# A change to a kernel

A Trainium2 kernel in raw Bass for eight cores. Each change is traced through the code before it is run; then its result is given, and at the end why.

## The inputs

From the reference program:

~~~python
D_MODEL = 1024
BATCH = 1
SEQ = 2048
DEPTH = 1
N_MEM = 256
GLA_HEADS = 4
GLA_DK = D_MODEL // 16
GLA_DV = D_MODEL // 8
GLA_RANK = 16
GLA_GATE_NORM = 16.0
GLA_CHUNK = 64
SB_HEADS = 4
SB_DH = D_MODEL // 16
SB_BLOCK = 128
SB_GROUPS = 8
MEM_HEADS = 4
MEM_DH = D_MODEL // 16
GLA_QK_W = GLA_HEADS * GLA_DK
GLA_V_W = GLA_HEADS * GLA_DV
SB_W = SB_HEADS * SB_DH
MEM_W = MEM_HEADS * MEM_DH
D_MIX = GLA_V_W + SB_W + MEM_W
SPLIT_NAMES = ("gla_q", "gla_k", "gla_v", "gla_gate", "gla_alpha",
               "sb_q", "sb_k", "sb_v", "sb_gate", "mem_q", "mem_gate")
SPLIT_SIZES = (GLA_QK_W, GLA_QK_W, GLA_V_W, GLA_V_W, GLA_RANK,
               SB_W, SB_W, SB_W, SB_W, MEM_W, MEM_W)
D_IN = 3088
ALPHA = (2.0 * DEPTH) ** 0.25
BETA = (8.0 * DEPTH) ** -0.25
LN_EPS = 1e-5
RMS_EPS = 1e-6
kernel_name = "gla_stickbreaking_memxattn_deepnorm_hybrid"
_drawn_inputs = setup_inputs
def setup_inputs(seed: int = 0) -> dict:
    key = jax.random.key(seed)
    ks = jax.random.split(key, 10)
    x = jax.random.normal(ks[0], (BATCH, SEQ, D_MODEL), jnp.float32)
    mem = jax.random.normal(ks[1], (BATCH, N_MEM, D_MODEL), jnp.float32)
    col_scale = np.full((D_IN,), D_MODEL ** -0.5, np.float32)
    off = 0
    for name, n in zip(SPLIT_NAMES, SPLIT_SIZES):
        if name in ("gla_v", "sb_v"):
            col_scale[off:off + n] *= BETA
        off += n
    w_in = jax.random.normal(ks[2], (DEPTH, D_MODEL, D_IN), jnp.float32) * jnp.asarray(col_scale)
    w_alpha2 = jax.random.normal(ks[3], (DEPTH, GLA_RANK, GLA_QK_W), jnp.float32) * GLA_RANK ** -0.5
    b_alpha = 0.1 * jax.random.normal(ks[4], (DEPTH, GLA_QK_W), jnp.float32)
    gla_norm_w = 1.0 + 0.02 * jax.random.normal(ks[5], (DEPTH, GLA_DV), jnp.float32)
    mkv_scale = np.concatenate([np.full((MEM_W,), D_MODEL ** -0.5, np.float32),
                                np.full((MEM_W,), D_MODEL ** -0.5 * BETA, np.float32)])
    w_mem_kv = jax.random.normal(ks[6], (DEPTH, D_MODEL, 2 * MEM_W), jnp.float32) * jnp.asarray(mkv_scale)
    w_out = jax.random.normal(ks[7], (DEPTH, D_MIX, D_MODEL), jnp.float32) * (D_MIX ** -0.5 * BETA)
    ln_g = 1.0 + 0.02 * jax.random.normal(ks[8], (DEPTH, D_MODEL), jnp.float32)
    ln_b = 0.02 * jax.random.normal(ks[9], (DEPTH, D_MODEL), jnp.float32)
    return {"x": x, "mem": mem, "w_in": w_in, "w_alpha2": w_alpha2, "b_alpha": b_alpha,
            "gla_norm_w": gla_norm_w, "w_mem_kv": w_mem_kv, "w_out": w_out,
            "ln_g": ln_g, "ln_b": ln_b}
def setup_inputs(seed=0):
    import zlib
    import numpy as np
    out = dict(_drawn_inputs(seed))
    spreads = {}
    factors = {'mem': 6.657,
     'b_alpha': 6.255,
     'gla_norm_w': 43.02,
     'w_mem_kv': 5.744,
     'ln_g': 8.984,
     'ln_b': 8.555}
    for name, (base, spread) in spreads.items():
        noise = np.random.default_rng([zlib.crc32(name.encode()), seed]).standard_normal(out[name].shape)
        drawn = base * np.exp(spread * noise) if base else spread * noise
        out[name] = __import__('jax').numpy.asarray(drawn.astype(out[name].dtype))
    for name, factor in factors.items():
        out[name] = (out[name] * factor).astype(out[name].dtype)
    return out
~~~

## The kernel

This version passes the check below. Parts that the changes do not touch are left out, as marked.

~~~python
import concourse.bass as bass
from concourse import mybir
from concourse.alu_op_type import AluOpType as ALU
from contextlib import ExitStack
F32 = mybir.dt.float32
F32R = mybir.dt.float32r
I32 = mybir.dt.int32
AX = mybir.AxisListType
ACT = mybir.ActivationFunctionType
CORES = 8
P = 128
T = 2048
D = 1024
KC = D // P
OWN = T // CORES
TILES = OWN // P
NPAIR = T // OWN
NPRE = NPAIR - 1
BANK = 512
N_MEM = 256
GLA_H, DK, DV, RANK = 4, 64, 128, 16
SB_H, DH = 4, 64
MEM_H = 4
PAIRS = GLA_H // 2
W = PAIRS * P
MB = N_MEM // P
HW = SB_H * DH
# ... lines 28 to 40 left out
XQ = 4
GATE_COLS = [GG, GG + 2 * P, SG, MG]
X_OWN = 2
HALF, LO_ROW, BIAS_ROW = P // 2, 2 * RANK, 3 * RANK
STACK = HALF + BIAS_ROW + 1
W_EARLY = (GLA_H, GLA_H + 1)
RAW = KC // 2 * VKA
def load_table(nc, table):
    nc.scalar.add_instruction(mybir.InstLoadActFuncSet(name=nc.get_next_instruction_name(), ins=[], outs=[],
# ... lines 50 to 56 stand in the diff
    MEM = 0
    unit_at = {name: n for n, name in enumerate(UNITS)}
    item_at = {name: n for n, name in enumerate(ITEMS)}
    place = {"ga": "x1", "gk": "va", "gq": "vb", "mq": "x1", "sq": "va", "gv0": "wk", "km": "vb", "vm": "x1", "wk": "wk"}
    reader = {"wk": "gv0", "mq": "ga", "sq": "gk", "km": "gq", "vm": "mq", "wvka0": "sq", "wvka1": "km", "next": "vm"}
    dram = {"mem": ins["memT"].rearrange("p k t -> p (k t)"), "next": ins["xT"][0].rearrange("p k t -> p (k t)"),
            "km": ins["w_mem"][0], "vm": ins["w_mem"][1], "wk": ins["w_k"]}
# ... lines 64 to 69 left out
    with ExitStack() as ctx:
        sb = lambda n, s, d=F32: ctx.enter_context(nc.sbuf_tensor(n, s, d))
        sem = lambda n: ctx.enter_context(nc.semaphore(n))
        ga_raw = sb("ga_raw", [P, KC * RANK + PAIRS])
        mem_words = [sb(f"mem_words_{part}", [P, MEM_H * OWN + 2 * N_MEM], F32R) for part in ("hi", "lo")]
# ... lines 75 to 81 left out
        w2 = sb("w2", [2 * RANK, GLA_H * DK])
        b2 = ga_raw[:, KC * RANK:]
        logit, soft = o_sb[:, 0:PAIRS, :], o_sb[:, PAIRS:2 * PAIRS, :]
# ... lines 85 to 99 left out
        x_loaded, x_rounded, x_split = [sem(f"own_x_loaded{q}") for q in range(XQ)], sem("own_x_rounded"), sem("own_x_split")
# ... lines 101 to 103 left out
        made = sem("constants_made")
# ... lines 105 to 108 left out
        logit_ready, logit_taken, abs_taken, soft_exp, log_done, la_done, summed = (sem(n) for n in (
            "own_logit_ready", "logit_taken", "abs_taken", "soft_exp", "log_done", "own_la_done", "summed"))
        g_copied, diffs, abs_done, fac_done, m_done = (sem(n) for n in (
# ... lines 112 to 158 left out
        def x_quarter(q, *xs):
            ks = slice(q * KC // XQ, (q + 1) * KC // XQ)
# ... lines 161 to 171 left out
        def _(sp):
            for q in range(XQ):
                sp.dma_start(quarter_raw(q), ins["x_gk"][q]).then_inc(x_loaded[q], 16)
            sp.dma_start(ga_raw[:, :], ins["w_ga"]).then_inc(ga_loaded, 16)
            sp.dma_start(w2[:, :], ins["w_alpha2"]).then_inc(dec_loaded, 16)
            for n in range(2):
                sp.dma_start(parts(f"gq{n}")[0], dram[f"gq{n}"]).then_inc(loaded[2] if n else gq0_loaded, 16)
            for n, name in list(enumerate(LOADS))[RS:]:
                if n == RS:
                    sp.wait_ge(x_split, XQ)
                    sp.wait_ge(*split_done(f"gk{XQ - 1}"))
                elif LOADS[n - RS] == "gq":
                    sp.wait_ge(*split_done("gq1"))
                elif LOADS[n - RS] != "gk":
                    sp.wait_ge(*split_done(LOADS[n - RS]))
                sp.dma_start(raw_of(n)[:, 0:dram[name].shape[-1]], dram[name]).then_inc(loaded[n % RS], 16)
        @block.gpsimd
        def _(pool):
            nc.gpsimd.memset(places("ga")[0][:, 0:KC * P].bitcast(F32), 0.0).then_inc(pads_set, 1)
            pool.wait_ge(pads_set, 1)
            for pad in mq_pad:
                for half in range(2):
                    rows = slice((1 - half) * DH, (2 - half) * DH)
                    nc.gpsimd.memset(pad[rows, half::2, :].bitcast(F32), 0.0).then_inc(pads_set, 1)
# ... lines 196 to 203 stand in the diff
                                    pattern=[[-1, P]], channel_multiplier=1).then_inc(made, 1)
            nc.gpsimd.memset(level_mask[:, :, :], 1.0).then_inc(mask_step, 1)
            nc.gpsimd.memset(spread, 0.0).then_inc(spread_set, 1)
            for l, c in enumerate(LEVELS):
                for n, (base, sign) in enumerate(((0, 1), (c - 1, -1))):
                    view = level_mask[:, l, :].rearrange("p (b r) -> p b r", r=c)
                    pool.wait_ge(mask_step, 1 + 2 * l + n)
                    nc.gpsimd.affine_select(out=view, in_=view, compare_op=ALU.is_ge, fill=0.0, base=base,
                                            pattern=[[-2 * c * sign, P // (2 * c)], [0, c]],
                                            channel_multiplier=sign).then_inc(mask_step, 1)
# ... lines 214 to 220 stand in the diff
            def round_item(name):
                if name == "ga":
                    act.wait_ge(pads_set, 1)
# ... lines 224 to 233 left out
                raw, hi, _ = parts(name)
                nc.scalar.activation(hi, raw, ACT.Copy).then_inc(rounded, 1)
            def take(name):
# ... lines 237 to 251 left out
                else:
                    to = q_both if name == "sq" else mq_pad[0]
                    for half in range(2):
                        rows = slice(half * DH, (half + 1) * DH)
# ... lines 256 to 265 left out
            def take_g(s):
                act.wait_ge(summed, PAIRS * (s + 1))
                nc.scalar.activation(fac[:, s, FROM_START, :].rearrange("p (a t) -> p a t", t=P),
                                     gsum[:, :, s * P:(s + 1) * P], ACT.Copy, scale=1.0 / GATE_NORM).then_inc(g_copied, 1)
# ... lines 270 to 288 left out
            def spread_queries(s, b):
# ... lines 290 to 294 left out
                for l, c in list(enumerate(LEVELS))[2 * b:2 * b + 2]:
                    for half in range(2):
                        rows = slice(half * DK, (half + 1) * DK)
# ... lines 298 to 347 left out
        def _(dve):
            def split_item(name):
                dve.wait_ge(rounded, item_at[name] + 1)
                raw, hi, lo = parts(name)
                nc.vector.tensor_tensor(lo, raw, hi.bitcast(F32), ALU.subtract).then_inc(split, 1)
            def take(name):
# ... lines 354 to 358 left out
                if name in ("sq", "mq"):
                    hi, lo = (q_both, q_both) if name == "sq" else mq_pad
                    for half in range(2):
                        rows = slice(half * DH, (half + 1) * DH)
# ... lines 363 to 374 left out
            def maxima(s):
# ... lines 376 to 379 left out
                nc.vector.tensor_scalar(top[:, s, :], top[:, s, :], -SCALE, None, ALU.mult).then_inc(top_done, 1)
            def take_memory(s):
# ... lines 382 to 385 left out
                nc.vector.tensor_tensor(mem_out[:, s, :].rearrange("p (h d) -> p h d", d=DH),
                                        mo_ps[:, s, :].rearrange("p (h d) -> p h d", d=DH),
                                        inverse[:, s, :].rearrange("p (h a) -> p h a", a=1).to_broadcast([P, MEM_H, DH]),
                                        ALU.mult).then_inc(mo_read, 1)
# ... lines 390 to 392 left out
            def multiply(s):
                dve.wait_ge(fac_done, s + 1)
                dve.wait_ge(*taken("gq"))
                for l, c in enumerate(LEVELS):
                    view = blocks(fac[:, s, l, :], c)
                    nc.vector.tensor_tensor(view, roles(s, c), view, ALU.mult)
                if s == 0:
                    nc.vector.tensor_tensor(fac[:, s, TO_END, :], qk[:, s, 0:W], fac[:, s, TO_END, :], ALU.mult)
                    nc.vector.tensor_copy(end_decay[:, :], fac[:, s, FROM_START, :].rearrange(
# ... lines 402 to 408 stand in the diff
                    if l:
                        dve.wait_ge(overlaid, s * (NL + 1) + l)
                    dve.wait_ge(*((lev_ready, 4 * s + l // 2 + 1) if l < NL else (kq_ready, s + 1)))
                    if l == NL:
                        ins_ = nc.vector.copy_predicated(
                            att[:, s], ident[:, :].bitcast(I32).rearrange("p (h t) -> p h t", h=1).to_broadcast([P, GLA_H, P]),
# ... lines 415 to 423 left out
            for q in range(XQ):
                dve.wait_ge(x_rounded, q + 1)
                (hi, lo), raw = x_quarter(q, x_hi, x_lo)
                nc.vector.tensor_tensor(lo, raw, hi.bitcast(F32), ALU.subtract).then_inc(x_split, 1)
# ... lines 428 to 440 left out
            nc.vector.scalar_tensor_tensor(soft[:, :, :], logit[:, :, :], 0.0, soft[:, :, :], ALU.min, ALU.subtract
                                           ).then_inc(la_done, 1)
            dve.wait_ge(la_done, 1)
            dve.wait_ge(unit_set, 1)
            for s in range(TILES):
                for a in range(PAIRS):
                    cols = slice(s * P, (s + 1) * P)
# ... lines 448 to 474 left out
        def _(pe):
            def run(name, *between):
# ... lines 477 to 497 left out
                elif name == "gk":
                    for q in range(XQ):
                        pe.wait_ge(x_split, q + 1)
# ... lines 501 to 536 left out
            def scores(s):
# ... lines 538 to 540 left out
                for h in range(MEM_H):
                    out_ = wide_ps[:, h // 2, h % 2 * N_MEM:(h % 2 + 1) * N_MEM]
                    q = [m[:, h, s * P:(s + 1) * P] for m in mq_pad]
                    for n, (a, b) in enumerate(three_passes(*q, km[0][:, h // 2, :], km[1][:, h // 2, :])):
                        last = nc.tensor.matmul(out_, a, b, start=(n == 0), stop=(n == 2))
# ... lines 546 to 552 stand in the diff
                last.then_inc(pt_ready, 1)
            def memory_output(s):
                pe.wait_ge(pt_done, s + 1)
# ... lines 556 to 573 left out
            def keys_queries(s):
                if s:
                    pe.wait_ge(overlaid, s * (NL + 1))
                for odd in range(2):
                    if odd:
                        pe.wait_ge(even_done, s + 1)
                    for h in range(odd, GLA_H, 2):
                        rows, a = head_rows(h), h // 2
                        last = nc.tensor.matmul(kq_ps[:, h * P:(h + 1) * P], qk[rows, s, a * P:(a + 1) * P],
# ... lines 583 to 589 stand in the diff
                last.then_inc(turned, 1)
            run("gk")
            run("ga")
# ... lines 593 to 606 left out
def stick_prefix(nc, ins, x_hi, x_lo, x_raw, wk, wvka, q_both, v_ps, kt_ps, ident, k_all, ga_all, o_sb, gate, w2_raw, w2, low_0, k_ps):
    NUNIT = NPAIR * SB_H
    SIG, PROD = 2, 3
# ... lines 610 to 615 left out
    with ExitStack() as ctx:
        sb = lambda n, s, d=F32: ctx.enter_context(nc.sbuf_tensor(n, s, d))
        ps = lambda n, s: ctx.enter_context(nc.psum_tensor(n, s, F32))
        sem = lambda n: ctx.enter_context(nc.semaphore(n))
# ... lines 620 to 625 left out
        wT = [sb(f"wT_{part}", [P, 2, 2, TILES, P], F32R) for part in ("hi", "lo")]
# ... lines 627 to 630 left out
        x_rounded, x_split = sem("pre_x_rounded"), sem("pre_x_split")
# ... lines 632 to 643 left out
        QUARTERS = SB_H
# ... lines 645 to 649 left out
        def quarter(j, h):
            ks = slice(h * KC // QUARTERS, (h + 1) * KC // QUARTERS)
# ... lines 652 to 685 left out
        def _(pool):
# ... lines 687 to 690 left out
            for n in range(SB_H):
                pool.wait_ge(sig_done, n + 1)
                for t in range(TILES):
                    for buf, fill in ((beta, 0.0), (keep, 1.0)):
                        part = buf[:, n % SIG, t, :]
# ... lines 696 to 700 left out
        def _(act):
            def round_x(j, h):
# ... lines 703 to 705 left out
                raw, hi, _ = quarter(j, h)
# ... lines 707 to 890 left out
        def _(pe):
# ... lines 892 to 958 left out
            def weighted_sum(n):
# ... lines 960 to 963 left out
                for i in range(2):
                    for part in range(2):
                        last = nc.tensor.matmul(ob[:, h, :], v_both[:, j % 2, i, h, :, :].rearrange("p b d -> p (b d)"),
# ... lines 967 to 969 left out
                                                skip_group_check=True)
# ... lines 971 to 985 left out
            for n in range(NUNIT):
# ... lines 987 to 996 left out
                if 1 <= j < LAST and h == 0:
                    pe.wait_ge(x_split, QUARTERS * j)
# ... lines 999 to 1006 left out
                run(todo, half, len(todo))
                if n:
# ... lines 1009 to 1015 stand in the diff
        sem = lambda n: ctx.enter_context(nc.semaphore(n))
        X_AT = lambda p: (NPRE + len(GATE_COLS) + 1 + p) % 2
        K_READ = 2 * D // (2 * HW)
        x_raw = [x_words[:, X_AT(n), 0:2 * D].rearrange("p (i d) -> p i d", d=D) for n in range(2)]
        own_hi, own_lo = x_hi[:, X_OWN], x_lo[:, X_OWN]
# ... lines 1021 to 1036 stand in the diff
        x_loaded = [sem(f"xn_loaded{s}") for s in range(2)]
        low_set, low_turned, low_rounded, low_copied, low_done = (sem(n) for n in (
            "low_set", "low_turned", "low_rounded", "low_copied", "low_done"))
        rounded_set, la_rounded, la_split = sem("rounded_set"), sem("la_rounded"), sem("la_split")
        logit_ready, abs_done, exp_done, ln_done, la_done = (sem(n) for n in (
            "logit_ready", "abs_done", "sp_exp_done", "ln_done", "la_done"))
# ... lines 1043 to 1049 stand in the diff
        v1_ready, v1_taken = sem("v1_ready"), sem("v1_taken")
        mem_turned, ahead_gated, ahead_rounded = (sem(n) for n in ("mem_turned", "ahead_gated", "ahead_rounded"))
        mem_ps = mt[:, 6:8, :].rearrange("p k c -> p (k c)").rearrange("p (a t) -> p a t", t=P)
        v1_ps = s_ps[:, :, :].rearrange("p a c -> p (a c)").rearrange("p (i c) -> p i c", i=TILES)
        block = ctx.enter_context(nc.Block())
        def low_columns(b):
            cols = slice((b - 1) * BANK, min(b * BANK, NPRE * OWN - BANK))
            return cols, mt[0:RANK].rearrange("p k c -> p (k c)")[:, cols]
        @block.sync
        def _(sp):
            for p in range(NPRE):
                if p >= 2:
                    sp.wait_ge(x_split, 2 * (p - 1))
                if p:
                    sp.dma_start(x_raw[p % 2], ins["x_pre"][p]).then_inc(x_loaded[p % 2], 16)
                with nc.allow_non_contiguous_dma(reason="128 weights, once"):
# ... lines 1066 to 1082 stand in the diff
                    pool.wait_ge(low_copied, b - 1)
                cols, _ = low_columns(b)
                nc.gpsimd.tensor_copy(low_t[HALF:HALF + RANK, cols], low_t[0:RANK, cols].bitcast(F32)).then_inc(low_copied, 1)
            pool.wait_ge(low_copied, KC // 2 - 1)
        @block.scalar
        def _(act):
            def softplus(p):
# ... lines 1090 to 1096 stand in the diff
                act.wait_ge(abs_done, p + 1)
                nc.scalar.activation(view, view, ACT.Exp, scale=-1.0).then_inc(exp_done, 1)
                act.wait_ge(exp_done, p + 1)
                nc.scalar.activation(view, view, ACT.Ln, bias=1.0).then_inc(ln_done, 1)
            def round_la(p):
                act.wait_ge(la_done, p + 1)
                if p >= 2:
                    act.wait_ge(cum_ready, 2 * (p - 1) + 1)
                nc.scalar.activation(la_parts[0][:, p % 2], la[:, p % 2], ACT.Copy).then_inc(la_rounded, 1)
            def decays(p, i):
                act.wait_ge(cum_ready, 2 * p + 2 - i)
                if p >= 2 and i:
                    act.wait_ge(kd_split, p - 1)
                nc.scalar.activation(dec[:, p % 2, i, :], cum[:, 0:W], ACT.Exp, scale=1.0 / GATE_NORM).then_inc(dec_done, 1)
            def round_kd(p):
                act.wait_ge(kd_done, p + 1)
                if p >= 2:
                    act.wait_ge(m_done, p - 1)
                nc.scalar.activation(kd_hi[:, p % 2], dec[:, p % 2], ACT.Copy).then_inc(kd_rounded, 1)
            def round_x(p, i):
                if i == 0:
                    act.wait_ge(x_loaded[p % 2], (p + 1) // 2 * 16)
                if p >= 2 and i == 0:
                    act.wait_ge(m_done, p - 1)
                nc.scalar.activation(x_hi[:, p % 2, i], x_raw[p % 2][:, i], ACT.Copy).then_inc(x_rounded, 1)
# ... lines 1122 to 1124 left out
            for b in range(1, KC // 2):
                act.wait_ge(low_turned, b)
                cols, turned = low_columns(b)
                nc.scalar.activation(low_t[0:RANK, cols], turned, ACT.Copy).then_inc(low_rounded, 1)
# ... lines 1129 to 1141 left out
            for p in range(1, NPRE):
# ... lines 1143 to 1151 left out
                if p + 3 < NPRE:
                    softplus(p + 3)
                if p == NPRE - 3:
# ... lines 1155 to 1167 stand in the diff
                dve.wait_ge(low_rounded, b)
                cols, turned = low_columns(b)
                nc.vector.tensor_tensor(low_t[LO_ROW:LO_ROW + RANK, cols], turned, low_t[0:RANK, cols].bitcast(F32), ALU.subtract
                                        ).then_inc(low_done, 1)
            def log_decay(p):
                dve.wait_ge(ln_done, p + 1)
                s = p % 2
                nc.vector.scalar_tensor_tensor(la[:, s].rearrange("p i c -> p (i c)"), logit[s][:, :], 0.0,
                                               soft[:, s].rearrange("p i c -> p (i c)"), ALU.min, ALU.subtract).then_inc(la_done, 1)
            def split_la(p):
                dve.wait_ge(la_rounded, p + 1)
                nc.vector.tensor_tensor(la_parts[1][:, p % 2], la[:, p % 2], la_parts[0][:, p % 2].bitcast(F32), ALU.subtract
                                        ).then_inc(la_split, 1)
            def decay_keys(p):
                dve.wait_ge(dec_done, 2 * p + 2)
                nc.vector.tensor_tensor(dec[:, p % 2], dec[:, p % 2], k_all[:, p], ALU.mult).then_inc(kd_done, 1)
# ... lines 1184 to 1187 left out
            def split_x(p, i):
                if p:
                    dve.wait_ge(x_rounded, 2 * (p - 1) + i + 1)
                nc.vector.tensor_tensor(x_lo[:, p % 2, i], x_raw[p % 2][:, i], x_hi[:, p % 2, i].bitcast(F32), ALU.subtract
                                        ).then_inc(x_split, 1)
            def gate_ahead(first, parts):
                view = gate[:, :, first:first + 2, :]
# ... lines 1195 to 1200 stand in the diff
            for b in range(1, KC // 2):
                split_low(b)
            dve.wait_ge(mem_turned, 1)
            gate_ahead(GLA_H + 2, mem_ps.rearrange("p (s c) t -> p s c t", s=TILES))
# ... lines 1205 to 1216 left out
            dve.wait_ge(v1_ready, 1)
            nc.vector.tensor_copy(gv[:, :, 2 * P:4 * P], v1_ps).then_inc(v1_taken, 1)
            log_decay(3)
            for p in range(1, NPRE):
# ... lines 1221 to 1228 left out
                if p + 3 < NPRE:
                    log_decay(p + 3)
                if p == NPRE - 3:
# ... lines 1232 to 1250 stand in the diff
                for n in range(4, 2 * NPRE):
                    cols, turned = low_columns(n // 4)
                    last = nc.tensor.transpose(turned[:, n % 4 * P:(n % 4 + 1) * P], ga_all[:, n // 2, n % 2, :], ident[:])
                    if n % 4 == 3 or n == 2 * NPRE - 1:
                        last.then_inc(low_turned, 1)
            def logits(p):
                if p >= 2:
                    pe.wait_ge(low_done, p // 2)
                    pe.wait_ge(low_copied, p // 2)
                    pe.wait_ge(la_done, p - 1)
# ... lines 1261 to 1266 left out
            def sums(p, i):
                pe.wait_ge(la_split, p + 1)
                if p == 0 and i:
                    pe.wait_ge(rounded_set, 2)
# ... lines 1271 to 1276 left out
                for n, (a, b) in enumerate(ops):
                    last = nc.tensor.matmul(cum[:, 0:W], a[:, :], b, start=(p == 0 and i == 1 and n == 0), stop=(n == len(ops) - 1),
                                            skip_group_check=True)
                last.then_inc(cum_ready, 1)
            def outer(p, i, ks):
                pe.wait_ge(x_split, 2 * p + i + 1)
                pe.wait_ge(kd_split, p + 1)
                for k in ks:
# ... lines 1285 to 1288 left out
                    cols = slice(k * P, (k + 1) * P)
                    ops = three_passes(x_hi[:, p % 2, i, cols], x_lo[:, p % 2, i, cols], kd_hi[:, p % 2, i, :], kd_lo[:, p % 2, i, :])
                    for n, (x, kd) in enumerate(ops):
# ... lines 1292 to 1298 stand in the diff
                    cols = slice(k * 2 * P, (k + 1) * 2 * P)
                    for n, (w, x) in enumerate(three_passes(wv1[0][:, cols], wv1[1][:, cols], own_hi[:, k], own_lo[:, k])):
                        last = nc.tensor.matmul(v1_ps[:, i, :], x[:, i * P:(i + 1) * P], w,
                                                start=(k == 0 and n == 0), stop=(k == KC - 1 and n == 2))
                if i and k == KC - 1:
                    last.then_inc(v1_ready, 1)
# ... lines 1305 to 1324 left out
            for p in range(1, NPRE):
# ... lines 1326 to 1331 left out
                    sums(p + 1, 0)
                outer(p, 0, range(first + KC // 2, KC))
# ... lines 1334 to 1351 stand in the diff
    g = fac[:, n, FROM_START, :]
    for l, c in enumerate(LEVELS):
        gm = g.rearrange("p (n h c) -> p n h c", h=2, c=c)[:, :, 0:1, c - 1:c].rearrange("p n a b -> p n (a b)")
        view = lambda ap: ap.rearrange("p (n c) -> p n c", c=2 * c)
        engine.tensor_tensor(view(fac[:, n, l, :]), view(g), gm.to_broadcast([P, W // (2 * c), 2 * c]), ALU.subtract)
# ... lines 1357 to 1363 stand in the diff
    EARLY = len(W_EARLY)
# ... lines 1365 to 1378 stand in the diff
        mixed = o_sb[:, :, :].rearrange("p h t -> p (h t)").rearrange("p (s c) -> p s c", s=TILES)
        eps = sb("eps", [P, 2])
        g_hi, g_lo = own_parts(x_hi), own_parts(x_lo)
# ... lines 1382 to 1384 left out
        y = x_own
# ... lines 1386 to 1391 left out
        w_rounded, w_split = sem("wo_rounded"), sem("wo_split")
# ... lines 1393 to 1400 left out
        HALVES = slice(0, D // 2), slice(D // 2, D)
        def split_weights(engine, k):
            hi, lo = w_parts(k)
# ... lines 1404 to 1407 left out
        def _(pool):
            pool.wait_ge(scaled, 1)
            nc.gpsimd.tensor_tensor(y[:, 0, :], y[:, 0, :], ln_c[:, :], ALU.add).then_inc(shifted, 1)
        @block.scalar
        def _(act):
            def round_w(first, end):
                for k in W_ORDER[first:end]:
                    nc.scalar.activation(w_parts(k)[0], w_raw[:, k, :], ACT.Copy).then_inc(w_rounded, 1)
            def root_mean_square(s):
# ... lines 1417 to 1422 left out
                nc.scalar.activation(rms[:, s, :], square_sum[:, s, :], ACT.Ln, bias=eps[:, 0:1], scale=1.0 / DV).then_inc(mean_ln, 1)
# ... lines 1424 to 1453 left out
        def _(dve):
# ... lines 1455 to 1493 left out
            def residual(s, c):
                dve.wait_ge(y_ready, 2 * s + c + 1)
                cols = HALVES[c]
# ... lines 1497 to 1528 left out
        def _(pe):
# ... lines 1530 to 1535 left out
            def attend(s):
                if s:
                    pe.wait_ge(st_done, 1)
                for h in (0, 2, 1, 3):
                    rows, a = head_rows(h), h // 2
# ... lines 1541 to 1554 left out
            def project(s, c, k):
                n = W_ORDER.index(k)
                if s == 0 and c == 0 and n >= EARLY:
                    pe.wait_ge(w_split, n - EARLY + 1)
# ... lines 1559 to 1577 left out
SHAPES = {
    "x_gk": (XQ, P, D), "xT": (NPRE, P, KC, OWN), "memT": (P, KC, N_MEM), "x_pre": (NPRE, P, 2, D), "x_own": (P, TILES, D),
    "w_own": (len(D_COLS), P, 2 * D), "w_gate": (len(GATE_COLS), P, 2 * D), "w_mem": (2, P, 2 * D), "w_gv": (2, P, 2 * D), "w_ga": (P, KC * RANK + PAIRS),
    "w_k": (P, 2 * D), "w_vka": (2, P, KC // 2 * VKA), "w_decay": (STACK, GLA_H * DK), "w_alpha2": (2 * RANK, GLA_H * DK),
    "gla_norm_w": (1, DV), "w_out": (P, KC, D), "ln_g": (1, D), "ln_b": (1, D),
}
def hybrid_layer(nc, ins, out):
    with ExitStack() as ctx:
# ... lines 1586 to 1592 stand in the diff
        gate = sb("gate", [P, TILES, KC, P])
        gv = sb("gv", [P, TILES, GLA_H * DV])
        qs = sb("qs", [P, TILES, W])
        att = sb("att", [P, TILES, GLA_H, P])
        kd, end_decay = sb("kd", [P, W]), sb("end_decay", [P, PAIRS])
        mem_out = sb("mem_out", [P, TILES, HW])
        o_sb = sb("o_sb", [P, SB_H, OWN])
        state = sb("state", [P, TILES, PAIRS, DV])
        k_all, ga_all = sb("k_all", [P, NPRE, 2, HW]), sb("ga_all", [P, NPRE, 2, RANK])
        x_raw = sb("x_raw", [P, 2, RAW])
        x_hi, x_lo = two(ctx, "x", [P, X_OWN + 1, KC, OWN])
        wk = two(ctx, "wk", [P, 2, KC, P])
        middle = ctx.enter_context(ExitStack())
        k_ps = middle.enter_context(nc.psum_tensor("k_ps", [P, BANK], F32))
        with ExitStack() as first:
# ... lines 1608 to 1625 stand in the diff
    hybrid_layer(nc, ins, out)
    return nc
def lay_out(inputs):
# ... lines 1629 to 1631 left out
    rows = lambda w: w.reshape(KC, P, -1).transpose(1, 0, 2)
    chunks = lambda w: w.reshape(KC, P, 2, P).transpose(1, 2, 0, 3).reshape(P, 2 * D)
    cols = lambda at, n: w_in[:, at:at + n]
# ... lines 1635 to 1671 left out
~~~

## The check

Each version is built for the chip and then run in the instruction-level simulator with its race detector on. The run must end, and the outputs must be finite and agree with the reference within bounds. A version can fail by a data race, a semaphore race, a deadlock, NaN or inf, wrong values, a read of memory that it has not written, or a refusal by the build. The simulator fills memory that was never written with NaN and refuses most reads of bytes that still belong to an earlier tile.

## Change 1, to the kernel above

~~~diff
--- before.py
+++ after.py
@@ -50,7 +50,7 @@
                                                        act_func_set_id=table))
 def three_passes(hi, lo, x_hi, x_lo):
     return ((hi, x_hi), (hi, x_lo), (lo, x_hi))
-def project_own(nc, ins, ident, later, ones, x_hi, x_lo, x_raw, wk, wvka, q_both, gate, gv, qs, att, kd, end_decay, mem_out, o_sb, state, scratch, units_ps, k_ps):
+def project_own(nc, ins, ident, later, x_hi, x_lo, x_raw, wk, wvka, q_both, gate, gv, qs, att, kd, end_decay, mem_out, o_sb, state, scratch, units_ps, k_ps):
     UNITS = ["gk", "ga", "gq", "mq", "sq", "gv0", "km", "vm", "sv", "sk"]
     ITEMS = ["gk0", "gk1", "gk2", "gk3", "ga", "gq0", "gq1", "mq", "sq", "gv0", "mem", "km", "vm", "wvka0", "wvka1", "wk", "next"]
     PIECES = {"gk": XQ, "gq": 2}
@@ -196,8 +196,7 @@
             pool.wait_ge(pads_set, 5)
             nc.gpsimd.memset(ident[:], 0.0).then_inc(made, 1)
             nc.gpsimd.memset(later[:], 1.0).then_inc(made, 1)
-            nc.gpsimd.memset(ones[:], 1.0).then_inc(made, 1)
-            pool.wait_ge(made, 3)
+            pool.wait_ge(made, 2)
             nc.gpsimd.affine_select(out=ident[:], in_=ident[:], compare_op=ALU.not_equal, fill=1.0, base=0,
                                     pattern=[[-1, P]], channel_multiplier=1).then_inc(made, 1)
             nc.gpsimd.affine_select(out=later[:], in_=later[:], compare_op=ALU.is_gt, fill=0.0, base=0,
@@ -214,7 +213,7 @@
             nc.gpsimd.memset(att[:, :, :, :], 0.0).then_inc(att_set, 1)
             pool.wait_ge(att_set, 1)
             pool.wait_ge(mask_step, 1 + 2 * NL)
-            pool.wait_ge(made, 5)
+            pool.wait_ge(made, 4)
         @block.scalar
         def _(act):
             load_table(nc, EXP_LN_SET)
@@ -402,7 +401,7 @@
                         "p (a t) -> p a t", t=P)[:, :, P - 1:P].rearrange("p a b -> p (a b)"))
                 nc.vector.tensor_tensor(qs[:, s, :], qk[:, s, W:2 * W], fac[:, s, FROM_START, :], ALU.mult).then_inc(m_done, 1)
             def overlay(s, first, end):
-                dve.wait_ge(made, 5)
+                dve.wait_ge(made, 4)
                 dve.wait_ge(att_set, 1)
                 dve.wait_ge(mask_step, 1 + 2 * NL)
                 for l in range(first, end):
@@ -546,7 +545,7 @@
                 last.then_inc(s_ready, 1)
             def turn_probs(s):
                 pe.wait_ge(exp_done, s + 1)
-                pe.wait_ge(made, 5)
+                pe.wait_ge(made, 4)
                 for j in range(MEM_H * MB):
                     last = nc.tensor.transpose(wide_ps[:, j // 4, j % 4 * P:(j % 4 + 1) * P],
                                                probs[:, s, j // MB, j % MB * P:(j % MB + 1) * P], ident[:])
@@ -583,7 +582,7 @@
                                                 qk[rows, s, W + a * P:W + (a + 1) * P], start=True, stop=True)
                     last.then_inc(kq_ready if odd else even_done, 1)
             def turn_keys():
-                pe.wait_ge(made, 5)
+                pe.wait_ge(made, 4)
                 pe.wait_ge(m_done, 1)
                 for a in range(PAIRS):
                     last = nc.tensor.transpose(kd_ps[:, a * P:(a + 1) * P], fac[:, 0, TO_END, a * P:(a + 1) * P], ident[:])
@@ -1009,7 +1008,7 @@
                     weighted_sum(n - 1)
             first_logits()
             weighted_sum(NUNIT - 1)
-def gla_prefix(nc, ins, x_hi, x_lo, x_words, wk, k_all, ga_all, ident, later, ones, w2, low_0, k_ps, state, gate, gv, mem_out, o_sb, w_raw, loads):
+def gla_prefix(nc, ins, x_hi, x_lo, x_words, wk, k_all, ga_all, ident, later, w2, low_0, k_ps, state, gate, gv, mem_out, o_sb, w_raw, w_early, loads):
     with ExitStack() as ctx:
         sb = lambda n, s, d=F32: ctx.enter_context(nc.sbuf_tensor(n, s, d))
         ps = lambda n, s: ctx.enter_context(nc.psum_tensor(n, s, F32))
@@ -1021,16 +1020,21 @@
         g_hi, g_lo = own_parts(x_hi), own_parts(x_lo)
         by_token = lambda x: x[:, 0:2].rearrange("p s k t -> p s (k t)").rearrange("p s (i d) -> p s i d", d=D)
         wv1 = [w[:, :, :, :].rearrange("p a k c -> p (a k c)") for w in wk]
-        mt_sb, wv_b = x_words[:, X_AT(NPRE - 1), 0:2 * D].rearrange("p (k c) -> p k c", c=W), x_words[:, X_AT(NPRE), 0:2 * D]
-        wv_raw = (k_all[:, 0:K_READ].rearrange("p n i c -> p (n i c)"), wv_b)
+        wv_raw = k_all[:, 0:K_READ].rearrange("p n i c -> p (n i c)")
         x_hi, x_lo = by_token(x_hi), by_token(x_lo)
-        low_t = sb("low_t", [STACK, NPRE * OWN - BANK], F32R)
+        low_words = sb("low_words", [P, NPRE * OWN - BANK], F32R)
+        low_t = low_words[0:STACK]
+        pair_of = lambda x: x.rearrange("p (s i c) -> p s i c", s=2, c=W)
         soft = sb("soft", [P, 2, 2, W])
-        la = sb("la", [P, 2, 2, W])
-        la_parts = [sb(f"la_{part}", [P, 2, 2, W], F32R) for part in ("hi", "lo")]
+        la = soft
+        la_parts = [pair_of(w_early[0][:, n]) for n in range(2)]
+        wv0 = [x[:, (NPRE - 2) % 2].rearrange("p i d -> p (i d)") for x in (x_hi, x_lo)]
         later_r, up_to_r = sb("later_r", [P, P], F32R), sb("up_to_r", [P, P], F32R)
         dec = sb("dec", [P, 2, 2, W])
         kd_hi, kd_lo = (sb(f"kd_{part}", [P, 2, 2, W], F32R) for part in ("hi", "lo"))
+        mt_hi = sb("mt_hi", [P, KC // 2, 2, W], F32R)
+        mt_lo = [*(x[:, (NPRE - 2) % 2] for x in (kd_hi, kd_lo)),
+                 *(low_words[:, n * BANK:(n + 1) * BANK].rearrange("p (k c) -> p k c", c=W) for n in range(2))]
         cum, s_ps, mt = ps("cum", [P, BANK]), ps("s_ps", [P, PAIRS, 2 * DV]), ps("mt", [P, KC, W])
         logit = [k_ps, ps("logit", [P, BANK])]
         wv_loaded = sem("wv_loaded")
@@ -1043,7 +1047,7 @@
         cum_ready, dec_done, kd_done, kd_rounded, kd_split = (sem(n) for n in (
             "cum_ready", "dec_done", "kd_done", "kd_rounded", "kd_split"))
         x_rounded, x_split, m_done = sem("xn_rounded"), sem("xn_split"), sem("gm_done")
-        mt_taken = [sem("mt_taken_act"), sem("mt_taken_dve")]
+        mt_rounded, mt_split = sem("mt_rounded"), sem("mt_split")
         later_loaded = sem("later_loaded")
         w_rounded, w_split = sem("wo_early_rounded"), sem("wo_early_split")
         s_ready, s_done = sem("gs_ready"), sem("gs_done")
@@ -1066,17 +1070,14 @@
                     for place, src in loads[p:p + 1] if p < NPRE - 1 else loads[p:]:
                         sp.dma_start(place, src).then_inc(later_loaded, 16)
             sp.wait_ge(kd_done, K_READ)
-            sp.dma_start(wv_raw[0], ins["w_gv"][0]).then_inc(wv_loaded, 16)
-            sp.wait_ge(x_split, 2 * (NPRE - 1))
-            sp.dma_start(wv_raw[1], ins["w_gv"][1]).then_inc(wv_loaded, 16)
+            sp.dma_start(wv_raw, ins["w_gv"][0]).then_inc(wv_loaded, 16)
             sp.wait_ge(later_loaded, 16 * len(loads))
         @block.gpsimd
         def _(pool):
             nc.gpsimd.memset(low_t[:, :].bitcast(F32), 1.0).then_inc(low_set, 1)
             nc.gpsimd.tensor_copy(later_r[:, :], later[:, :]).then_inc(rounded_set, 1)
-            nc.gpsimd.tensor_tensor(up_to_r[:, :], ones[:, :], later[:, :], ALU.subtract).then_inc(rounded_set, 1)
             pool.wait_ge(low_set, 1)
-            pool.wait_ge(rounded_set, 2)
+            pool.wait_ge(rounded_set, 1)
             for b in range(1, KC // 2):
                 pool.wait_ge(low_rounded, b)
                 if b > 1:
@@ -1090,7 +1091,7 @@
                 if p:
                     act.wait_ge(logit_ready, p)
                 if p >= 2:
-                    act.wait_ge(la_done, p - 1)
+                    act.wait_ge(la_split, p - 1)
                 s = p % 2
                 view = soft[:, s].rearrange("p i c -> p (i c)")
                 nc.scalar.activation(view, logit[s][:, :], ACT.Abs).then_inc(abs_done, 1)
@@ -1155,13 +1156,16 @@
                     act.wait_ge(ahead_gated, 2)
                     act.wait_ge(v1_ready, 1)
                     nc.scalar.activation(g_hi[:, :, GLA_H:KC], gate[:, :, GLA_H:KC], ACT.Copy).then_inc(ahead_rounded, 1)
+            act.wait_ge(wv_loaded, 16)
+            act.wait_ge(m_done, NPRE - 1)
+            nc.scalar.activation(wv0[0], wv_raw, ACT.Copy).then_inc(w_rounded, 1)
             act.wait_ge(later_loaded, 16 * len(loads))
-            act.wait_ge(v1_ready, 1)
+            act.wait_ge(cum_ready, 2 * NPRE)
             for n, k in enumerate(W_EARLY):
-                nc.scalar.activation(early_parts(wk)[0][:, n], w_raw[:, k], ACT.Copy).then_inc(w_rounded, 1)
-            act.wait_ge(m_done, NPRE)
-            for b in range(0, KC // 2, 2):
-                nc.scalar.activation(mt_sb[:, 2 * b:2 * b + 2, :], mt[:, 2 * b:2 * b + 2, :], ACT.Copy).then_inc(mt_taken[0], 1)
+                nc.scalar.activation(w_early[0][:, n], w_raw[:, k], ACT.Copy).then_inc(w_rounded, 1)
+            for b in range(KC // 2):
+                act.wait_ge(m_done, NPRE + b)
+                nc.scalar.activation(mt_hi[:, b], mt[:, 2 * b:2 * b + 2, :], ACT.Copy).then_inc(mt_rounded, 1)
         @block.vector
         def _(dve):
             def split_low(b):
@@ -1195,6 +1199,7 @@
                 for s in range(TILES):
                     last = nc.vector.tensor_tensor(view[:, s], parts[:, s], view[:, s], ALU.mult)
                 last.then_inc(ahead_gated, 1)
+            nc.vector.tensor_scalar(up_to_r[:, :], later[:, :], -1.0, 1.0, ALU.mult, ALU.add).then_inc(rounded_set, 1)
             split_x(0, 0)
             log_decay(0)
             split_la(0)
@@ -1232,19 +1237,22 @@
                     dve.wait_ge(ahead_rounded, 1)
                     nc.vector.tensor_tensor(g_lo[:, :, GLA_H:KC], gate[:, :, GLA_H:KC], g_hi[:, :, GLA_H:KC].bitcast(F32),
                                             ALU.subtract)
+            dve.wait_ge(w_rounded, 1)
+            nc.vector.tensor_tensor(wv0[1], wv_raw, wv0[0].bitcast(F32), ALU.subtract).then_inc(w_split, 1)
             for n, k in enumerate(W_EARLY):
-                dve.wait_ge(w_rounded, n + 1)
-                hi, lo = early_parts(wk)
+                dve.wait_ge(w_rounded, n + 2)
+                hi, lo = w_early
                 nc.vector.tensor_tensor(lo[:, n], w_raw[:, k], hi[:, n].bitcast(F32), ALU.subtract).then_inc(w_split, 1)
-            dve.wait_ge(m_done, NPRE)
-            for b in range(1, KC // 2, 2):
-                nc.vector.tensor_copy(mt_sb[:, 2 * b:2 * b + 2, :], mt[:, 2 * b:2 * b + 2, :]).then_inc(mt_taken[1], 1)
+            for b in range(KC // 2):
+                dve.wait_ge(mt_rounded, b + 1)
+                nc.vector.tensor_tensor(mt_lo[b], mt[:, 2 * b:2 * b + 2, :], mt_hi[:, b].bitcast(F32), ALU.subtract
+                                        ).then_inc(mt_split, 1)
             dve.wait_ge(s_ready, 1)
             for half in range(2):
                 rows = slice(half * DK, (half + 1) * DK)
                 nc.vector.tensor_copy(state[rows, 0, :, :], s_ps[rows, :, half * DV:(half + 1) * DV]).then_inc(s_done, 1)
             dve.wait_ge(s_done, 2)
-            dve.wait_ge(w_split, len(W_EARLY))
+            dve.wait_ge(w_split, len(W_EARLY) + 1)
         @block.tensor
         def _(pe):
             def turn_low():
@@ -1292,7 +1300,9 @@
                         last = nc.tensor.matmul(mt[:, k, :], x, kd, start=(p == 0 and i == 0 and k % 2 == 0 and n == 0),
                                                 stop=(p == NPRE - 1 and i == 1 and k % 2 == 1 and n == 2),
                                                 skip_group_check=True)
-                if i and KC - 1 in ks:
+                    if p == NPRE - 1 and i and k % 2:
+                        last.then_inc(m_done, 1)
+                if p < NPRE - 1 and i and KC - 1 in ks:
                     last.then_inc(m_done, 1)
             def own_values(i, ks=range(KC)):
                 for k in ks:
@@ -1334,18 +1344,18 @@
                 if p + 3 < NPRE:
                     logits(p + 3)
                 outer(p, 1, range(KC))
-            pe.wait_ge(wv_loaded, 32)
+            pe.wait_ge(w_split, 1)
             pe.wait_ge(v1_taken, 1)
-            for a in range(PAIRS):
-                rows = slice(a * P, (a + 1) * P)
-                for k in range(KC):
-                    if a == 0 and k % 2 == 0:
-                        pe.wait_ge(mt_taken[k // 2 % 2], k // 4 + 1)
-                    last = nc.tensor.matmul(s_ps[:, a, :], mt_sb[:, k, rows], wv_raw[a][:, k * 2 * DV:(k + 1) * 2 * DV],
-                                            start=(k == 0), stop=(k == KC - 1))
+            for k in range(KC):
+                if k % 2 == 0:
+                    pe.wait_ge(mt_split, k // 2 + 1)
+                for a, words in enumerate((wv0, wv1)):
+                    rows = slice(a * P, (a + 1) * P)
+                    cols = [w[:, k * 2 * DV:(k + 1) * 2 * DV] for w in words]
+                    for n, (m, w) in enumerate(three_passes(mt_hi[:, k // 2, k % 2, rows], mt_lo[k // 2][:, k % 2, rows], *cols)):
+                        last = nc.tensor.matmul(s_ps[:, a, :], m, w, start=(k == 0 and a == 0 and n == 0),
+                                                stop=(k == KC - 1 and a == 1 and n == 2), skip_group_check=True)
             last.then_inc(s_ready, 1)
-def early_parts(wk):
-    return [w[:, :, :, :].rearrange("p a k c -> p (a k c)").rearrange("p (n d) -> p n d", d=D) for w in wk]
 def own_parts(x):
     return x[:, X_OWN].rearrange("p k t -> p (k t)").rearrange("p (s k t) -> p s k t", s=TILES, t=P)
 def subtract_references(engine, fac, n):
@@ -1357,7 +1367,7 @@
     view = lambda ap: ap.rearrange("p (n c) -> p n c", c=P)
     return engine.tensor_tensor(view(fac[:, n, TO_END, :]), view(g), view(g)[:, :, P - 1:P].to_broadcast([P, PAIRS, P]),
                                    ALU.subtract)
-def finish_own(nc, ident, gate, gv, qs, att, kd, end_decay, o_sb, state, x_hi, x_lo, wk, w_raw, x_own, nw, ln_w, ln_c, out):
+def finish_own(nc, ident, gate, gv, qs, att, kd, end_decay, o_sb, state, x_hi, x_lo, wk, w_raw, w_early, x_own, nw, ln_w, ln_c, out):
     AHEAD = range(GLA_H, KC)
     BEHIND = range(GLA_H)
     W_ORDER = [*AHEAD, *BEHIND]
@@ -1365,14 +1375,15 @@
     with ExitStack() as ctx:
         sb = lambda n, s, d=F32: ctx.enter_context(nc.sbuf_tensor(n, s, d))
         sem = lambda n: ctx.enter_context(nc.semaphore(n))
-        hi_place = sb("wo_hi", [P, KC - EARLY, D], F32R)
+        last_place = sb("wo_hi", [P, KC - EARLY - GLA_H, D], F32R)
+        hi_places = [*(w[:, :, :, :].rearrange("p a k c -> p (a k c)").rearrange("p (n d) -> p n d", d=D) for w in wk), last_place]
         lo_places = [x[:, 0:2].rearrange("p s k t -> p (s k t)").rearrange("p (n d) -> p n d", d=D) for x in (x_hi, x_lo)]
         def w_parts(k):
             n = W_ORDER.index(k)
             if n < EARLY:
-                return [w[:, n] for w in early_parts(wk)]
+                return [w[:, n] for w in w_early]
             n -= EARLY
-            return hi_place[:, n], lo_places[n // GLA_H][:, n % GLA_H]
+            return hi_places[n // 2][:, n % 2], lo_places[n // GLA_H][:, n % GLA_H]
         square_sum = sb("square_sum", [P, TILES, GLA_H])
         rms = sb("rms", [P, TILES, GLA_H])
         newton = sb("newton", [P, 2, TILES, 2 * GLA_H])
@@ -1586,7 +1597,7 @@
         tensor = lambda c, n, s, d=F32: c.enter_context(nc.sbuf_tensor(n, s, d))
         two = lambda c, n, s: [tensor(c, f"{n}_{part}", s, F32R) for part in ("hi", "lo")]
         sb = lambda n, s: tensor(ctx, n, s)
-        ident, later, ones = sb("ident", [P, P]), sb("later", [P, P]), sb("ones", [P, P])
+        ident, later = sb("ident", [P, P]), sb("later", [P, P])
         w2_raw = sb("w2_raw", [STACK, GLA_H * DK])
         w2_parts = ctx.enter_context(nc.sbuf_tensor("w2_parts", [STACK, GLA_H * DK], F32R))
         low_0 = ctx.enter_context(nc.sbuf_tensor("low_0", [STACK, BANK], F32R))
@@ -1608,18 +1619,19 @@
             wvka = two(first, "wvka", [P, KC, VKA])
             q_both = first.enter_context(nc.sbuf_tensor("q_both", [P, SB_H, OWN], F32R))
             v_ps, kt_ps = (first.enter_context(nc.psum_tensor(n, [P, BANK], F32)) for n in ("v_ps", "kt_ps"))
-            project_own(nc, ins, ident, later, ones, x_hi, x_lo, x_raw, wk, wvka, q_both, gate, gv, qs, att, kd, end_decay, mem_out, o_sb, state, k_all, (v_ps, kt_ps), k_ps)
+            project_own(nc, ins, ident, later, x_hi, x_lo, x_raw, wk, wvka, q_both, gate, gv, qs, att, kd, end_decay, mem_out, o_sb, state, k_all, (v_ps, kt_ps), k_ps)
             stick_prefix(nc, ins, x_hi, x_lo, x_raw, wk, wvka, q_both, v_ps, kt_ps, ident, k_all, ga_all, o_sb, gate, w2_raw, w2_parts, low_0, k_ps)
         w_raw, x_own = sb("wo_raw", [P, KC, D]), sb("x_own", [P, TILES, D])
         nw, ln_w, ln_c = sb("nw", [P, 1]), sb("ln_w", [P, D]), sb("ln_c", [P, D])
+        w_early = two(ctx, "w_early", [P, len(W_EARLY), D])
         quarter = KC // 4
         loads = [(x_own[:, :, :], ins["x_own"]),
                  *((w_raw[:, k:k + quarter], ins["w_out"][:, k:k + quarter]) for k in (4, 6, 0, 2)),
                  (nw[:, :], ins["gla_norm_w"].rearrange("o (p a) -> p (o a)", a=1)),
                  (ln_w[:, :], ins["ln_g"][0].partition_broadcast(P)), (ln_c[:, :], ins["ln_b"][0].partition_broadcast(P))]
-        gla_prefix(nc, ins, x_hi, x_lo, x_raw, wk, k_all, ga_all, ident, later, ones, w2_parts, low_0, k_ps, state, gate, gv, mem_out, o_sb, w_raw, loads)
+        gla_prefix(nc, ins, x_hi, x_lo, x_raw, wk, k_all, ga_all, ident, later, w2_parts, low_0, k_ps, state, gate, gv, mem_out, o_sb, w_raw, w_early, loads)
         middle.close()
-        finish_own(nc, ident, gate, gv, qs, att, kd, end_decay, o_sb, state, x_hi, x_lo, wk, w_raw, x_own, nw, ln_w, ln_c, out)
+        finish_own(nc, ident, gate, gv, qs, att, kd, end_decay, o_sb, state, x_hi, x_lo, wk, w_raw, w_early, x_own, nw, ln_w, ln_c, out)
 def build_program(nc):
     ins = {name: nc.dram_tensor(f"in_{name}", shape, F32, kind="ExternalInput").ap() for name, shape in SHAPES.items()}
     out = nc.dram_tensor("out", (TILES, P, D), F32, kind="ExternalOutput").ap()
~~~

### Trace

1. Hunks in order.
 - `project_own` loses `ones`. `made` now counts 4, with waits moved 3→2 and 5→4.
 - `gla_prefix` gains `w_early`. `low_words` becomes 128 partitions with `low_t` inside it, `la = soft`, and `la_parts` lie in `w_early[0]`.
 - `wv0` lies in slot 1 of x hi/lo. `mt_hi` is new. `mt_lo` lies in kd slot 1 and `low_words`.
 - `mt_taken` becomes `mt_rounded`/`mt_split`. One `w_gv` DMA is gone.
 - `up_to_r` moves from Pool to Vector, still on `rounded_set`. Pool's wait goes 2→1.
 - `softplus` waits on `la_split`.
 - `m_done` counts per bank at the last pair. The final product is three float32r passes with `wv0` and `wv1`.
 - `finish_own` puts late weight halves in `wk` and `last_place`.

2. `made`: Pool does memset `ident` (1), memset `later` (2), `wait_ge(made, 2)`, then two `affine_select` (3, 4). Every printed wait for all constants asks 4, so none asks for a fifth increment. The users of `ones` were its memset and the old `up_to_r` subtraction, both gone.

3. `m_done`, with NPRE = 7. `if p < NPRE - 1 and i and KC - 1 in ks` gives 1..6 for p = 0..5. For p = 6, i = 1, the increment is inside the k loop at k = 1, 3, 5, 7, giving 7, 8, 9, 10. Scalar waits `NPRE + b` = 7, 8, 9, 10. `mt` has 256 fp32 per k, so bank b holds k = 2b and 2b+1. Scalar reads bank 0 after its last matmul while TensorE writes bank 1. Vector reads bank b only after `mt_rounded >= b + 1`, when Scalar has left that bank. No bank is shared at one time.

4. `wv0`: slot (7-2)%2 = 1 of the token view, 2048 words. Its last x tenant is p = 5; p = 6 uses slot 0. Scalar waits `m_done >= 6`, which is outer(5, 1) complete. Vector writes the lo half after `w_rounded >= 1`, which inherits that. The DMA into `k_all[:, 0:4]` waits `kd_done >= 4`, so pairs 0..3 are consumed, and `wv_loaded >= 16` is the full count of the only DMA on it. Pairs 4..6 lie outside the range.

5. `mt_lo`: `kd_hi[:, 1]` and `kd_lo[:, 1]` were last read by outer(5). `low_words` columns 0:512 and 512:1024 fit in 1280, and were last read by `logits(5)`, issued before the last outer. Writes follow `mt_rounded`, hence `m_done >= 7`; matmuls complete in program order. All 128 partitions are written before TensorE reads them behind `mt_split >= k // 2 + 1`. Four trips give 1..4, and k = 6 asks 4.

6. Could `la = soft` be overwritten early? `log_decay` is elementwise in place (min(logit, 0) minus soft). `softplus(p)` now waits `la_split >= p - 1`. For p = 2 that is split_la(0), which itself follows `la_rounded >= 1`, so both readers are done. p = 6 asks 5, split_la(4). A deadlock would need `softplus(3)` queued ahead of `round_la(1)` on Scalar; those calls are left out, so nothing is concluded.

7. `la_parts`: `w_early[0][:, n]` has 1024 words, viewed [P, 2, 2, 256]. Scalar overwrites it with output weights after `cum_ready >= 14`, which is all 2·7 sums. `wk` is no longer overwritten in this block, so `wv1` is intact when the last product reads it, with `own_values`' column layout `k * 2 * P`. Weight counts: `w_rounded` 1 for `wv0`, then 2 and 3; Vector waits 1, then `n + 2` = 2 and 3. `w_split` ends at 3 = `len(W_EARLY) + 1`.

8. Final product: `s_ps` is 2·256 fp32, one bank. `start` is set only at k = 0, a = 0, n = 0. The Trainium skill's PSUM page says such a matmul clears the whole bank's bits, so the a = 1 columns overwrite on their first matmul and accumulate later. `v1_taken` protects the alias `v1_ps`. Operands are float32r throughout, each written under a float32r name by Scalar or Vector. The new subtractions have at most one PSUM input, and their SBUF inputs start at partition 0.

9. `finish_own`: n - EARLY = 0..5 maps to wk hi 0,1, wk lo 0,1, last_place 0,1. `last_place` has 8-2-4 = 2 rows. `lo_places` is unchanged.

10. Space in `gla_prefix`, bytes per partition. VKA is not printed; 528 is assumed.
 - gate..state without k_all: 27648. k_all 14336, ga_all 896, x_raw 16896, x hi/lo 49152, wk 16384.
 - ident + later 1024, w2_raw 1024, w2_parts 1024, low_0 2048. w_raw 32768, x_own 8192, ln_w + ln_c 8192, w_early 16384.
 - Local: low_words 5120, soft 4096, later_r + up_to_r 1024, dec 4096, kd 8192, mt_hi 8192.
 - Total 226688, plus tiny tensors, against 229376 active. The previous version sums to 214912, already above 212992 on the same assumption, so the smaller figure does not appear to bind here. No refusal can be shown.

11. `rounded_set`. Before, Pool made both increments and waited 2, the full count. Now Pool has
 `nc.gpsimd.tensor_copy(later_r[:, :], later[:, :]).then_inc(rounded_set, 1)`
 and Vector has
 `nc.vector.tensor_scalar(up_to_r[:, :], later[:, :], -1.0, 1.0, ALU.mult, ALU.add).then_inc(rounded_set, 1)`.
 Pool then does `pool.wait_ge(rounded_set, 1)`. Does anything order the two increments? Vector's instruction heads its part of the block with no wait. Pool waits only on its own `low_set`. The skill's overview says engines run in parallel and synchronize only through semaphores. So value 1 can come from Pool's copy or from Vector's `tensor_scalar`, and the wait can pass while `later_r` is unwritten.

12. Does the ambiguity damage data? The first sum is sums(0, 1), since `start` is at i == 1. It carries `pe.wait_ge(rounded_set, 2)`, the full count, so both matrices are written before TensorE reads them. The values stay right. The ambiguous wait remains, at the start of the block on every schedule. Elsewhere the printed code keeps unordered sources on separate semaphores (`x_loaded[q]`, the old `mt_taken` pair) or waits for the full total (`later_loaded`).

13. Weighing. Buffer reuse, counts, accumulation flags and banks close on printed lines. Two places stay open: the left-out order behind `softplus(3)`, and the narrow space total. The one fault shown by printed lines is the partial wait on `rounded_set`, which increments from two unordered engines can meet. The forecast is a semaphore race reported at the start of `gla_prefix`. The doubt is whether the detector objects to a wait whose order no data needs.

Verdict before the run: it fails with a semaphore race (chance of passing: 36 in 100).

### Result

The version failed with a semaphore race.

~~~text
SemaphoreRace: Pool (I-3900) waits for semaphore $197 rounded_set >= 1, which can be met by Pool (I-3897) (incremented it to 1) and also by DVE (I-4078) (incremented it to 2): on hardware the wait may pass after either.
~~~

## Trying a fix

Step 11 found this fault: Pool's I-3900 asks `rounded_set` for 1, while Pool's I-3897 and DVE's unordered I-4078 each add one. The repair makes Pool ask for the full total of 2, as TensorE already does; no other printed wait shows the slip.

~~~diff
--- before.py
+++ after.py
@@ -1078,5 +1078,5 @@
             nc.gpsimd.tensor_copy(later_r[:, :], later[:, :]).then_inc(rounded_set, 1)
             pool.wait_ge(low_set, 1)
-            pool.wait_ge(rounded_set, 1)
+            pool.wait_ge(rounded_set, 2)
             for b in range(1, KC // 2):
                 pool.wait_ge(low_rounded, b)
~~~

Two increments exist, so a wait for 2 needs both, in whichever order they land. Vector's increment heads its part of the block behind no wait, so Pool cannot be caught in a cycle. The new risk is small; the larger one is a fault that the message hid, such as `softplus(3)` waiting for a split that a left-out Scalar line feeds, or the reused buffers in `low_words` and `wk`. The printed counts close, so a pass is likely. Chance of passing: 85 in 100.

The patched version passed the check.

The run confirms that a wait for the full total removes the report and that no later fault was hidden; the patched version was not run on a chip. It cures the ambiguity and keeps the whole change. It adds one order: Pool now also waits for Vector's write of `up_to_r`, which its printed work does not read. The forecast's worry about `softplus(3)` was a guess at left-out lines. The printed code shows no other place to mend.

## Why change 1 failed

The message gives the rule: a wait must not be open to increments of two engines that nothing orders. A wait for the total of both is safe, since it passes only after both. Before the change both increments were Pool's and Pool waited for that total. Harm on a chip is not shown: Pool's later printed copies read neither matrix, and TensorE waits for the total itself.

The trace in hindsight. Step 11 decided it, and step 12 rightly adds that `pe.wait_ge(rounded_set, 2)` keeps the data sound. One sentence of step 6 is too narrow: a deadlock would not need `softplus(3)` in particular, since any `softplus(p)` with p >= 2 queued on Scalar ahead of `round_la(p - 2)` would block in the same way, and so would `log_decay(p)` queued on Vector ahead of `split_la(p - 2)`. The recounts of steps 2, 3, 4 and 7 hold: `made` 4; `m_done` 7, 8, 9, 10; `wv0` in slot 1; `w_split` 3. The space total of 226688 in step 10 rests on an assumed `VKA`, and step 6 leaves the order behind `softplus(3)` open because the `round_la` calls and most `split_la` calls are not printed. The patched version keeps the same buffers and calls, so its build and run settle both doubts in the simulator: the space suffices and no deadlock follows. The doubt of step 13, whether the detector objects where no data needs the order, is settled by the message.

To carry over. When one of several increments of a semaphore moves to another engine, check each wait on it that asks for less than the full count: unless each increment that the wait does not count is ordered after the wait, or after the increments that it does count, such a wait can be met by either engine.
